# A change to a kernel

A Trainium2 kernel in raw Bass. Each change is traced through the code before it is run; then its result is given, and at the end why.

## The inputs

From the reference program:

~~~python
D_MODEL = 2048
BATCH = 1
SEQ = 512
DEPTH = 1
CHUNK = 64
HEAD_DIM = 64
SWA_Q_HEADS = D_MODEL // 128
SWA_KV_HEADS = SWA_Q_HEADS // 4
SWA_WINDOW = 128
SWA_WINDOW_CHUNKS = SWA_WINDOW // CHUNK
SB_HEADS = D_MODEL // 128
SB_BLOCK = 128
N_MEM = 256
X_HEADS = 4
X_HEAD_DIM = 128
FFN_HIDDEN = -(-8 * D_MODEL // 768) * 256
ROPE_THETA = 10000.0
NORM_EPS = 1e-6
NEG_INF = -1e30
SWA_Q_W = SWA_Q_HEADS * HEAD_DIM
SWA_KV_W = SWA_KV_HEADS * HEAD_DIM
SB_W = SB_HEADS * HEAD_DIM
IN_SPLITS = (SWA_Q_W, SWA_Q_W + SWA_KV_W, SWA_Q_W + 2 * SWA_KV_W,
             SWA_Q_W + 2 * SWA_KV_W + SB_W, SWA_Q_W + 2 * SWA_KV_W + 2 * SB_W)
IN_WIDTH = SWA_Q_W + 2 * SWA_KV_W + 3 * SB_W
kernel_name = "hybrid_swa_sink_stickbreaking_gated_block"
_drawn_inputs = setup_inputs
def setup_inputs(seed: int = 0) -> dict:
    key = jax.random.key(seed)
    ks = jax.random.split(key, 24)
    f32 = jnp.float32
    def w(k, shape, fan_in):
        return jax.random.normal(k, shape, f32) * (fan_in ** -0.5)
    def gain(k, shape):
        return 1.0 + 0.02 * jax.random.normal(k, shape, f32)
    x = jax.random.normal(ks[0], (BATCH, SEQ, D_MODEL), f32)
    mem = jax.random.normal(ks[1], (BATCH, N_MEM, D_MODEL), f32)
    offset = jax.random.randint(ks[2], (BATCH, 1), 0, 4096, dtype=jnp.int32)
    positions = (jnp.arange(SEQ, dtype=jnp.int32)[None, :] + offset).astype(jnp.int32)
    return {
        "x": x,
        "mem": mem,
        "positions": positions,
        "norm_mix_g": gain(ks[3], (DEPTH, D_MODEL)),
        "w_in": w(ks[4], (DEPTH, D_MODEL, IN_WIDTH), D_MODEL),
        "sinks": 0.5 * jax.random.normal(ks[5], (DEPTH, SWA_Q_HEADS), f32),
        "w_branch_a": w(ks[6], (DEPTH, SWA_Q_W, D_MODEL), SWA_Q_W),
        "w_branch_b": w(ks[7], (DEPTH, SB_W, D_MODEL), SB_W),
        "w_gate": w(ks[8], (DEPTH, D_MODEL, 2 * D_MODEL), D_MODEL),
        "b_gate": 0.02 * jax.random.normal(ks[9], (DEPTH, 2 * D_MODEL), f32),
        "w_out": w(ks[10], (DEPTH, D_MODEL, D_MODEL), D_MODEL),
        "norm_cross_g": gain(ks[11], (DEPTH, D_MODEL)),
        "norm_mem_g": gain(ks[12], (DEPTH, D_MODEL)),
        "w_xq": w(ks[13], (DEPTH, D_MODEL, X_HEADS * X_HEAD_DIM), D_MODEL),
        "w_xkv": w(ks[14], (DEPTH, D_MODEL, 2 * X_HEADS * X_HEAD_DIM), D_MODEL),
        "w_xo": w(ks[15], (DEPTH, X_HEADS * X_HEAD_DIM, D_MODEL), X_HEADS * X_HEAD_DIM),
        "norm_ffn_g": gain(ks[16], (DEPTH, D_MODEL)),
        "w_gu": w(ks[17], (DEPTH, D_MODEL, 2 * FFN_HIDDEN), D_MODEL),
        "w_down": w(ks[18], (DEPTH, FFN_HIDDEN, D_MODEL), FFN_HIDDEN),
        "final_norm_g": gain(ks[19], (D_MODEL,)),
    }
def setup_inputs(seed=0):
    import zlib
    import numpy as np
    out = dict(_drawn_inputs(seed))
    spreads = {}
    factors = {'norm_mix_g': 6.066,
     'sinks': 8.0,
     'b_gate': 8.0,
     'norm_cross_g': 8.0,
     'norm_mem_g': 8.0,
     'norm_ffn_g': 4.146,
     'final_norm_g': 2.915}
    for name, (base, spread) in spreads.items():
        noise = np.random.default_rng([zlib.crc32(name.encode()), seed]).standard_normal(out[name].shape)
        drawn = base * np.exp(spread * noise) if base else spread * noise
        out[name] = __import__('jax').numpy.asarray(drawn.astype(out[name].dtype))
    for name, factor in factors.items():
        out[name] = (out[name] * factor).astype(out[name].dtype)
    return out
~~~

## The kernel

This version passes the check below. Parts that the changes do not touch are left out, as marked.

~~~python
import numpy as np
from contextlib import ExitStack, contextmanager
import concourse.bass as bass
from concourse import mybir
P = 128
D = 2048
S = 512
KT = D // P
HD = 64
HALF = HD // 2
SWA_HEADS, SWA_KV = D // 128, D // 128 // 4
SWA_W, KV_W = SWA_HEADS * HD, SWA_KV * HD
# ... lines 13 to 17 left out
FFN = -(-8 * D // 768) * 256
UK = 8
RING = 4
AHEAD = RING - 1
GROUP = 4
GROUPS = FFN // P // GROUP
# ... lines 24 to 37 left out
DIRECT = 2
MIXES = (FFN // P - DIRECT) // 2
MIX_UNITS = 8
U_MIX = U_FFN + 4 * DIRECT
U_DOWN = U_MIX + MIX_UNITS * MIXES
# ... lines 43 to 54 left out
SH = S // 2
PIECES = [(m, slice(0, S)) for m in range(WHOLE)] + [(m, slice(SH * h, SH * (h + 1))) for h in range(2)
# ... lines 57 to 59 left out
SCALED = [(0, 0, 4), (0, 4, 8), (0, 8, 12), (0, 12, 16), (1, 0, 4), (1, 4, 8), (1, 8, 12), (1, 12, 14), (1, 14, 16)]
# ... lines 61 to 69 left out
ROPED_FOR = tuple(max(ROPED.index(f"q{2 * d + 1}"), ROPED.index(f"k{2 * d // 4}")) + 1 for d in range(DUOS))
ROTATED = ((3, 4), (5, 6), (8, 9))
SB_OFF = (0, 512, 1024, 896)
SB_LEN = tuple(S - P * j for j in range(QT))
SB_COLS = sum(SB_LEN)
ROUND = float(3 << 22)
TWO_PI = (6.28125, 0.0019350051879882812, float(2 * np.pi - 6.28125 - 0.0019350051879882812))
PI_DOWN = 3.1415925
MERGED_EARLY = 6
WARMING = 12
B11, B12, B21, B22 = ((slice(UK * k, UK * (k + 1)), slice(S // 2 * t, S // 2 * (t + 1)))
                      for k in range(2) for t in range(2))
# ... lines 82 to 92 stand in the diff
    def at(self, k=0):
        v = self.n + k
        for i, stride in self.loops:
            v = i * stride + v
        return v
    def add(self, k=1):
        self.n += k
@contextmanager
def repeat(eng, times, strides):
    with eng.Fori(0, times) as i:
        began = [(t, t.n, s) for t, s in strides]
# ... lines 104 to 110 left out
def block_kernel(nc, w, xT, xN, memT, params, rope_const, pos, out):
    F32, F32R, BF16, I32 = mybir.dt.float32, mybir.dt.float32r, mybir.dt.bfloat16, mybir.dt.int32
    ALU, ACT, AX = mybir.AluOpType, mybir.ActivationFunctionType, mybir.AxisListType
    ctx = ExitStack()
    with ctx:
        def sb(name, shape, dt, stack=ctx):
            return stack.enter_context(nc.sbuf_tensor(name, shape, dt))
        def sem(name):
            return ctx.enter_context(nc.semaphore(name))
# ... lines 120 to 132 left out
        over_lo, over_hi = (over[:, n, :, :] for n in range(2))
# ... lines 134 to 158 left out
        with ExitStack() as a:
            sb("place_of_t_hi", [P, KT, S], F32, a)
            cg = sb("cg", [P, 2, S], F32, a)
            cu = sb("cu", [P, 2, S], F32, a)
# ... lines 163 to 177 left out
            mem = sb("mem", [P, KT, NM], F32, a)
        with ExitStack() as a:
            kx = sb("kx", [P, XH, NM], F32, a)
            vx = sb("vx", [P, 2, XH * XD], F32, a)
            s_x = sb("s_x", [P, 4, NM], F32, a)
            pt_x = sb("pt_x", [P, 2, S], F32, a)
        gt, sg = cg[:, 0, :], cu[:, 0, :]
        va_t = tuple(pr[0][:, 4 * n:4 * n + 4, :].rearrange("p a b -> p (a b)") for n in range(2))
        pos_t = qa[:, 0:S]
        gate_b, gate_a = (scaled, vt), (pos_t, rb)
# ... lines 188 to 194 stand in the diff
        half_done = sem("half_done")
        acc_free = sem("acc_free")
        par_in, pos_in, mem_in = sem("par_in"), sem("pos_in"), sem("mem_in")
        x_in = [sem(f"x_in{n}") for n in range(KT // X_TILES)]
        const_ready = sem("const_ready")
        x_tokens_in = [sem(f"x_tokens_in{t}") for t in range(QT)]
        token_squared, diag_ready, rstd_in = sem("token_squared"), sem("diag_ready"), sem("rstd_in")
        h_hi, h_lo = sem("h_hi"), sem("h_lo")
        mg_hi, mg_lo = sem("mg_hi"), sem("mg_lo")
        mem_hi, mem_lo = sem("mem_hi"), sem("mem_lo")
# ... lines 205 to 212 left out
        o_hi_done = sem("o_hi_done")
        ps_free = sem("ps_free")
        qk_hi_done, qk_lo_done = sem("qk_hi_done"), sem("qk_lo_done")
        tr_done, v_hi_done, va_ready = sem("tr_done"), sem("v_hi_done"), sem("va_ready")
        sig_ready, mix_ready = sem("sig_ready"), sem("mix_ready")
        ang_ready, trig_ready = sem("ang_ready"), sem("trig_ready")
        rot_ready, qa_ready = sem("rot_ready"), sem("qa_ready")
        s_done, max_ready, exp_ready, prob_ready = (sem(n) for n in ("s_done", "max_ready", "exp_ready", "prob_ready"))
        ptr_done, pt_ready = sem("ptr_done"), sem("pt_ready")
        hid_hi, hid_lo = sem("hid_hi"), sem("hid_lo")
        gate_stored, up_stored = sem("gate_stored"), sem("up_stored")
        mix_in = [sem(f"mix_in{n}") for n in range(4)]
        gate_scaled, up_scaled, sig_made, hid_mixed = (sem(n) for n in ("gate_scaled", "up_scaled", "sig_made", "hid_mixed"))
        direct_out = sem("direct_out")
        hid_in = [sem(f"hid_in{n}") for n in range(2)]
        x_spilled = [sem(f"x_spilled{n}") for n in range(2)]
        x_back = [sem(f"x_back{n}") for n in range(KT // X_TILES)]
        x_gained, t_made, t_hi_done, t_lo_done = (sem(n) for n in ("x_gained", "t_made", "t_hi_done", "t_lo_done"))
        sums_made = sem("sums_made")
        gated, hid_made, products_read = sem("gated"), sem("hid_made"), sem("products_read")
        products_done = sem("products_done")
        gate_t = nc.dram_tensor("gate_t", (FFN // P // 2, P, 2, S), F32).ap()
        up_t = nc.dram_tensor("up_t", (FFN // P // 2, P, 2, S), F32).ap()
        x_spill = nc.dram_tensor("x_spill", (P, KT, S), F32).ap()
        piece_done, gained = sem("piece_done"), sem("gained")
        out_ready, stored = sem("out_ready"), sem("stored")
        act_step, dve_step = sem("act_step"), sem("dve_step")
# ... lines 240 to 259 left out
        def hid_tile(slot, k):
            return act_tile(UK + GROUP * slot + k)
        def mix_raw(n):
            if n % 4 >= 2:
                return (over_lo, over_hi)[n % 4 - 2][:, 0:UK, SH:S]
            return raw[:, 2 * (n % 4):2 * (n % 4) + 2, :].rearrange("p r (b c) -> p (r b) c", b=4)
        def mix_half(hi, n):
            if n % 3 == 0:
                return (wm_hi if hi else wm_lo)[:]
            ring = (w_hi if hi else w_lo)[:].rearrange("p r (b c) -> p (r b) c", b=4)
            return ring[:, 7 * (n % 3 - 1):7 * (n % 3), :]
        def hid_part(slot, b):
            return slice(UK + GROUP * slot + b, UK + GROUP * slot + b + 2)
        def sig_tmp(b):
            return (cg, cu)[b // 2][:]
        def bank(n, i):
            if i == 0:
# ... lines 277 to 282 stand in the diff
            rows, bank = slice(HD * n, HD * n + HD), slice(S * n, S * (n + 1))
            return (rows, slice(2 * d, 2 * d + 2), slice(2 * P * hf, 2 * P * (hf + 1))), (rows, bank)
        block = ctx.enter_context(nc.Block())
        @block.sync
        def _(sp):
            def weights(n):
                if n >= RING:
                    sp.wait_ge(lo_done, n - RING + 1)
                sp.dma_start(raw[:, n % RING, :], w[n, :, :]).then_inc(raw_in[n % RING], 16)
            def features(c):
                part = slice(X_TILES * c, X_TILES * (c + 1))
                sp.dma_start(x[:, part, :], xT[:, part, :]).then_inc(x_in[c], 16)
            def tokens(t):
                sp.dma_start(x_tokens[:, t, :], xN[:, t, :]).then_inc(x_tokens_in[t], 16)
# ... lines 297 to 314 left out
            def ring(first, end):
                with sp.Fori(first, end) as i:
                    for s in range(RING):
                        sp.wait_ge(lo_done, i * RING + (s - RING + 1))
                        sp.dma_start(raw[:, s, :], w[i * RING + s, :, :]).then_inc(raw_in[s], 16)
            ring(2, U_OUT // RING + 1)
            sp.wait_ge(unit_done, U_OUT)
            for n in range(U_OUT + RING, U_OUT + 2 * RING):
                for c in range(2 * (n % RING), 2 * (n % RING) + 2):
                    part = slice(X_TILES * c, X_TILES * (c + 1))
                    sp.dma_start(x[:, part, :], xT[:, part, :]).then_inc(x_in[c], 16)
                sp.wait_ge(lo_done, n - RING + 1)
                sp.dma_start(raw[:, n % RING, :], w[n, :, :]).then_inc(raw_in[n % RING], 16)
            sp.wait_ge(mix_ready, KT)
            sp.dma_start(mem[:], memT).then_inc(mem_in, 16)
            ring(U_OUT // RING + 2, U_XO // RING)
            def spill(c):
                part = slice(X_TILES * c, X_TILES * (c + 1))
                sp.wait_ge(acc_free, A_XO + X_TILES * (c + 1))
                sp.dma_start(x_spill[:, part, :], x[:, part, :]).then_inc(x_spilled[c // 2 % 2], 16)
# ... lines 335 to 337 left out
                    spill(n - U_XO - 7)
                if n == U_XO + 13:
                    spill(7)
                    break
            for n in range(U_XO + 14, U_MIX):
                weights(n)
            for n in range(MIX_UNITS * MIXES):
                if n == 2:
                    sp.wait_ge(unit_done, U_MIX - 1)
                elif n != 3:
# ... lines 348 to 360 stand in the diff
                sp.dma_start(x[:, part, :], x_spill[:, part, :]).then_inc(x_back[c], 16)
            def late_weights(n):
                sp.wait_ge(lo_done, U_DOWN - 3 if n < 2 else U_DOWN - 2 if n < 4 else U_DOWN + n - RING + 1)
                sp.dma_start(raw[:, n % RING, :], w[U_DOWN + n, :, :]).then_inc(raw_in[n % RING], 16)
            for n in range(4):
# ... lines 366 to 373 stand in the diff
            for c in range(4, 8):
                x_in_again(c)
            for n in range(5, UNITS - U_DOWN):
                late_weights(n)
                g, at = divmod(n - 5, KT // 2)
                if at == 0 and g and g + 1 < GROUPS:
                    sp.wait_ge(unit_done, U_DOWN + KT // 2 * g)
                    hidden_in(g + 1)
            for n, (h, first, end) in enumerate(SCALED):
                tiles_, cols = slice(first, end), slice(SH * h, SH * (h + 1))
                sp.wait_ge(out_ready, n + 1)
                sp.dma_start(out[tiles_, :, cols].rearrange("m p s -> p m s"), x[:, tiles_, cols]).then_inc(stored, 16)
            sp.wait_ge(stored, 16 * len(SCALED))
        @block.gpsimd
        def _(pool):
            step = Tally()
            def link(ins):
                ins.then_inc(sq_ready, 1)
                step.add()
                pool.wait_ge(sq_ready, step.at())
# ... lines 394 to 404 left out
            def squares(tile, tmp, total):
                link(nc.gpsimd.tensor_tensor(tmp, tile, tile, ALU.mult))
# ... lines 407 to 423 left out
                    .then_inc(cross_summed, 1)
                pool.wait_ge(cross_summed, m + 1)
            for n in range(MIX_UNITS * MIXES):
                part = mix_raw(n)
                pool.wait_ge(mix_in[n % 4], 16 * (n // 4 + 1))
                link(nc.gpsimd.tensor_tensor(part[:, 4, :], part[:, 0, :], part[:, 1, :], ALU.subtract))
                link(nc.gpsimd.tensor_tensor(part[:, 5:7, :], part[:, 0:5:4, :],
                                             part[:, 3:4, :].broadcast_to([P, 2, 2 * P]), ALU.add))
                nc.gpsimd.tensor_tensor(part[:, 7, :], part[:, 2, :], part[:, 6, :], ALU.subtract).then_inc(sums_made, 1)
            for g in range(1, GROUPS):
# ... lines 434 to 440 stand in the diff
        @block.scalar
        def _(act):
            act.dma_start(par[:], params).then_inc(par_in, 16)
            hd, step, pair, out_no, tr = Tally(), Tally(), Tally(), Tally(), Tally()
            def link(ins):
                ins.then_inc(act_step, 1)
                step.add()
                act.wait_ge(act_step, step.at())
            converted = Tally()
            def convert(ahead=RING - 1):
                s = converted.n % RING
                loop = [(i, st // RING) for i, st in converted.loops]
                turn = converted.n // RING + 1 - (MIX_UNITS * MIXES // RING if converted.n >= U_DOWN else 0)
                for i, st in loop:
                    turn = i * st + turn
                act.wait_ge(raw_in[s], turn * 16)
                if converted.loops or converted.n >= RING:
                    act.wait_ge(unit_done, converted.at(-ahead))
                nc.scalar.activation(w_hi[:, s, :], raw[:, s, :], ACT.Copy).then_inc(hi_done, 1)
                converted.add()
            def units(n=1):
                for _ in range(n):
                    convert()
# ... lines 464 to 468 left out
            convert()
# ... lines 470 to 556 left out
            def gates(gate_tiles, first, merge=lambda first, n: None):
                def turn(m):
                    units(2)
                    out_no.add(2)
                    for b in range(2):
                        units(2)
                        sigmoid(gate_tiles[b], m + (b + 2 + first))
# ... lines 564 to 598 left out
            swa = Tally()
# ... lines 600 to 656 left out
            def merged_high(first, n):
                act.wait_ge(unit_done, U_OUT - 2)
                for m in range(first, first + n):
# ... lines 660 to 669 left out
            for half, dst in ((0, act_hi), (1, act2_hi)):
                with repeat(act, 2, [(converted, 4), (out_no, 4)]) as i:
                    for b in range(4):
                        units()
                        x_high(dst[:, i * 4 + b, :], i * 4 + (b + UK * half), G_CROSS)
            act.wait_ge(unit_done, U_X)
            act.wait_ge(mem_in, 16)
            def mem_high(first, n):
                for m in range(first, first + n):
# ... lines 679 to 744 left out
            def store_gate(p):
                act.dma_start(gate_t[p, :, :, :], cg[:]).then_inc(gate_stored, 16)
            def store_up(p):
                act.dma_start(up_t[p, :, :, :], cu[:]).then_inc(up_stored, 16)
            def direct_copy(dst):
                act.wait_ge(unit_done, U_FFN + 2 * (out_no.n - A_FFN + 1))
                out_no.add()
                nc.scalar.activation(dst, acc[(out_no.n - 1) % 2][:], ACT.Copy).then_inc(acc_free, 1)
            def hidden_high(slot, b):
                part = hid_part(slot, b)
                act.wait_ge(hid_mixed, mixed_no.at(1))
                mixed_no.add()
# ... lines 757 to 767 stand in the diff
            x_gain([*range(4), *range(UK, UK + 4)])
            act.wait_ge(x_spilled[1], 64)
            x_gain([*range(4, UK), *range(UK + 4, KT)])
            act.wait_ge(cross_summed, KT)
            direct_copy(cg[:, 0, :])
            units()
            std(4, ps[0], rstd, S)
            nc.scalar.preload_act_table_set("sigmoid_and_others")
            mixed_high(0)
            units()
            mixed_high(1)
            units()
            direct_copy(cu[:, 0, :])
            units()
            mix_convert()
            direct_copy(cg[:, 1, :])
            mix_convert()
            direct_copy(cu[:, 1, :])
            act.wait_ge(acc_free, A_DOWN)
            store_gate(0)
# ... lines 788 to 797 stand in the diff
                    act.wait_ge(products_read, READ_STEPS * (2 * p - 1))
# ... lines 799 to 807 stand in the diff
                    convert(2)
# ... lines 809 to 815 stand in the diff
                    store_up(p)
                if not last:
                    mix_convert(2)
            def group(slot):
                units(2)
                sigmoid_high(slot, 0)
                units(2)
                sigmoid_high(slot, 2)
                units()
                hidden_high(slot, 0)
# ... lines 826 to 838 left out
            def final_std(h):
                cols = slice(SH * h, SH * (h + 1))
# ... lines 841 to 843 left out
            with repeat(act, (GROUPS - 1) // 2, [(converted, KT), (mixed_no, 4), (sig_no, 4)]):
# ... lines 845 to 857 left out
        def _(dve):
            hd, step, pair, out_no, tr, sig = Tally(), Tally(), Tally(), Tally(), Tally(), Tally()
            converted, swa, hid = Tally(), Tally(), Tally()
            def link(ins):
                ins.then_inc(dve_step, 1)
                step.add()
                dve.wait_ge(dve_step, step.at())
            def units(n=1):
                for _ in range(n):
                    s = converted.n % RING
                    dve.wait_ge(hi_done, converted.at(1))
                    nc.vector.tensor_tensor(w_lo[:, s, :], raw[:, s, :], f(w_hi[:, s, :]), ALU.subtract)\
                        .then_inc(lo_done, 1)
                    converted.add()
# ... lines 872 to 875 left out
            unit = Tally()
# ... lines 877 to 880 left out
            def scale_out(dst, k=2):
                unit.add(k)
                dve.wait_ge(unit_done, unit.at())
                nc.vector.tensor_tensor(dst, output()[:], rstd[:], ALU.mult).then_inc(acc_free, 1)
# ... lines 885 to 889 left out
            h = Tally()
            def x_low(dst, hi, m, gain):
                dve.wait_ge(h_hi, h.at(1))
                nc.vector.scalar_tensor_tensor(dst, x[:, m, :], par[:, bass.ds(m + gain, 1)], f(hi),
                                               ALU.mult, ALU.subtract).then_inc(h_lo, 1)
# ... lines 895 to 905 left out
            for t in range(QT):
                last = nc.vector.tensor_scalar(diag[:, P * t:P * (t + 1)], ident[:], token_stat[:, 2, t:t + 1], None,
                                               ALU.mult)
            last.then_inc(diag_ready, 1)
            units(2)
            def z_out(n):
                dve.wait_ge(z_done, hd.at(1 + n))
                nc.vector.scalar_tensor_tensor(zb[n][:], ps[n][:, 0:SB_COLS], HD ** -0.5, sb_mask[:],
                                               ALU.mult, ALU.add).then_inc(zb_ready, 1)
# ... lines 915 to 918 left out
            def running_sum(n):
                dve.wait_ge(p_ready, hd.at(1 + n))
                for at, length in zip(SB_OFF, SB_LEN):
                    cols = slice(at, at + length)
                    last = nc.vector.tensor_tensor_scan(pf[n][:, cols], ones[:, 0:1].broadcast_to([P, length]),
                                                        pf[n][:, cols], 0.0, ALU.mult, ALU.add)
# ... lines 925 to 936 left out
            qk = Tally()
# ... lines 938 to 990 left out
            nc.vector.tensor_tensor(scaled[:], ps[1][:, 0:S], rstd[:], ALU.mult).then_inc(acc_free, 1)
# ... lines 992 to 1004 left out
            mixed = Tally()
            def gates(gate_tiles, first_pass):
                def branches(m, last=False):
                    for b in range(2):
# ... lines 1009 to 1017 left out
                        nc.vector.tensor_tensor(dst if first_pass else g, output()[:], g, ALU.mult)\
# ... lines 1019 to 1041 left out
            def merged_low(first, n):
                for m in range(first, first + n):
# ... lines 1044 to 1049 left out
            link(nc.vector.tensor_scalar(sin_t[:], sin_t[:], rc[:, 0:1], None, ALU.mult))
            link(nc.vector.tensor_scalar(pos_t, sin_t[:], 1 / (2 * np.pi), None, ALU.mult))
            link(nc.vector.tensor_scalar(pos_t, pos_t, ROUND, None, ALU.add))
            link(nc.vector.tensor_scalar(pos_t, pos_t, -ROUND, None, ALU.add))
            for c in TWO_PI:
                link(nc.vector.scalar_tensor_tensor(sin_t[:], pos_t, -c, sin_t[:], ALU.mult, ALU.add))
            link(nc.vector.tensor_scalar(cos_t[:], sin_t[:], np.pi / 2, None, ALU.add))
            link(nc.vector.tensor_scalar(pos_t, cos_t[:], np.pi, -2 * np.pi, ALU.is_gt, ALU.mult))
# ... lines 1058 to 1060 left out
            def rope(r):
# ... lines 1062 to 1072 left out
                link(nc.vector.tensor_tensor(dst, chunks(output()), chunks(cos_t), ALU.mult))
                nc.vector.tensor_tensor(rb[:], rb[:], sin_t[:], ALU.mult).then_inc(acc_free, 1)
# ... lines 1075 to 1080 left out
            def swa_max(d, hf):
# ... lines 1082 to 1087 left out
                for n in range(2):
                    sink = SINK + 2 * d + n
                    last = nc.vector.tensor_scalar(st[:, 0, 4 * n:4 * n + 4], st[:, 0, 4 * n:4 * n + 4],
                                                   HD ** -0.5, par[:, sink:sink + 1], ALU.mult, ALU.max)
                link(last)
                link(nc.vector.tensor_scalar(st[:, 1, :], st[:, 0, :], -1.0, None, ALU.mult))
# ... lines 1094 to 1098 left out
            def swa_prob(d, hf):
# ... lines 1100 to 1103 left out
                nc.vector.tensor_tensor(pr[hf][:], ps[hf][:, 0:2 * S].rearrange("p (b k) -> p b k", b=8),
                                        st[:, 5, :].unsqueeze(2).broadcast_to([P, 8, P]), ALU.mult)\
# ... lines 1106 to 1120 left out
            link(nc.vector.scalar_tensor_tensor(sin_t[:], sin_t[:], rc[:, 1:2], rstd[:], ALU.mult, ALU.mult))
            link(nc.vector.tensor_tensor(cos_t[:], cos_t[:], rstd[:], ALU.mult))
# ... lines 1123 to 1173 left out
            for half, hi, lo in ((0, act_hi, act_lo), (1, act2_hi, act2_lo)):
                with repeat(dve, 2, [(converted, 4), (unit, 4), (out_no, 4), (h, 4)]) as i:
                    for b in range(4):
# ... lines 1177 to 1179 left out
                        add_out(i * 4 + (b + UK * half))
                        x_low(lo[:, i * 4 + b, :], hi[:, i * 4 + b, :], i * 4 + (b + UK * half), G_CROSS)
            def mem_low(first, n):
                for m in range(first, first + n):
                    dve.wait_ge(mem_hi, m + 1)
                    nc.vector.scalar_tensor_tensor(mem_lo_v[:, m, :], mem[:, m, :], par[:, G_MEM + m:G_MEM + m + 1],
                                                   f(mem_hi_v[:, m, :]), ALU.mult, ALU.subtract).then_inc(mem_lo, 1)
# ... lines 1187 to 1193 left out
            def kv_out(dst):
                unit.add(2)
                dve.wait_ge(unit_done, unit.at())
                nc.vector.tensor_tensor(dst, output()[:, 0:NM], mem_stat[:], ALU.mult).then_inc(acc_free, 1)
# ... lines 1198 to 1205 left out
            def x_max(n):
# ... lines 1207 to 1209 left out
                nc.vector.tensor_scalar(stat_x[:, 1, :], stat_x[:, 0, :], -XD ** -0.5, None, ALU.mult)\
                    .then_inc(max_ready, 1)
            def x_prob(n):
                dve.wait_ge(exp_ready, swa.at(1))
                link(nc.vector.reciprocal(stat_x[:, 0, :], stat_x[:, 2, :]))
                nc.vector.tensor_tensor(s_x[:], s_x[:], stat_x[:, 0, :].unsqueeze(2).broadcast_to([P, 4, NM]),
                                        ALU.mult).then_inc(prob_ready, 1)
# ... lines 1217 to 1259 left out
            half = Tally(KT // 2)
            def mixed_sums(c):
                b11, b12, b21, b22 = (x[:, UK * k + 4 * c:UK * k + 4 * c + 4, SH * t:SH * (t + 1)]
# ... lines 1263 to 1273 left out
            def mix_low(n=1):
                for _ in range(n):
                    i = converted.n - U_MIX
                    dve.wait_ge(hi_done, converted.n + 1)
                    nc.vector.tensor_tensor(mix_half(False, i), mix_raw(i)[:, 1:8, :], f(mix_half(True, i)),
                                            ALU.subtract).then_inc(lo_done, 1)
                    converted.add()
            def hidden_low(slot, b):
                part = hid_part(slot, b)
                dve.wait_ge(hid_hi, hid.at(1))
                nc.vector.tensor_tensor(act_lo[:, part, :], over_lo[:, part, :], f(act_hi[:, part, :]), ALU.subtract)\
                    .then_inc(hid_lo, 1)
                hid.add()
            def read_products(g, dst, between=lambda: None):
                n = g % 2
                out = blocks(dst[:])
                def freed(ins):
# ... lines 1291 to 1293 left out
                def half(i, h):
                    return bank(n, i)[:, SH * h:SH * (h + 1)]
                def added(to, base, product, told=link):
                    link(nc.vector.tensor_tensor(to, product(1), base, ALU.add))
                    told(nc.vector.tensor_tensor(to, product(0), to, ALU.add))
                both_tiles = [P, 2, SH]
                dve.wait_ge(products_done, len(TOLD) * g + 1)
                link(nc.vector.tensor_copy(out[:, 1, :], half(0, 1)))
                link(nc.vector.tensor_tensor(out[:, 1, :], half(0, 0), out[:, 1, :], ALU.add))
                dve.wait_ge(products_done, len(TOLD) * g + 2)
                added(out[:, 0:4:3, :], out[:, 1:2, :].broadcast_to(both_tiles), lambda h: two_banks(0, h), freed)
                dve.wait_ge(products_done, len(TOLD) * g + 3)
# ... lines 1306 to 1315 stand in the diff
                if 1 <= i < ALL_DONE - 1 and i != FIRST_DONE - 1:
                    dve.wait_ge(squared, i + 1)
                    if i > 1:
                        dve.wait_ge(squares_added, i - 1 - (i >= FIRST_DONE))
                    cols = PIECES[i][1]
                    nc.vector.tensor_tensor(sq_sum[:, cols], sq_sum[:, cols], square_tmp[i % 2][:, cols], ALU.add)\
                        .then_inc(squares_added, 1)
            def add_piece(i):
                m, cols = PIECES[i]
                dve.wait_ge(piece_done, i - WHOLE + 1)
# ... lines 1326 to 1328 left out
                nc.vector.tensor_tensor(x[:, m, cols], x[:, m, cols], src[:, 0:SH], ALU.add).then_inc(acc_free, 1)
                add_final_square(i - 1)
            def final_rstd(h):
                cols = slice(SH * h, SH * (h + 1))
# ... lines 1333 to 1335 left out
            def final_scale(n):
                h, first, end = SCALED[n]
                tiles_, cols = slice(first, end), slice(SH * h, SH * (h + 1))
                last = max(i for i, (m, part) in enumerate(PIECES) if first <= m < end
                           and part in (slice(0, S), cols))
                dve.wait_ge(gained, last + 1)
                nc.vector.tensor_tensor(x[:, tiles_, cols], x[:, tiles_, cols],
                                        rstd[:, cols].unsqueeze(1).broadcast_to([P, end - first, SH]), ALU.mult)\
                    .then_inc(out_ready, 1)
            def down(m, last=False, first=False, between=lambda: None):
                if not (first and m == 0):
                    units()
                if first:
                    dve.wait_ge(x_back[m // X_TILES], 16)
                dve.wait_ge(half_done, half.at(1))
                add_out(m)
                if last:
                    add_final_square(m - 1)
                between()
                dve.wait_ge(unit_done, unit.at(1))
                add_out(m + 1)
                if last:
                    add_final_square(m)
                unit.add()
                half.add()
                if first and m == 0:
                    units()
            units()
            mixed_sums(0)
            units()
            mixed_sums(1)
            units()
            mixed_low(0)
            units()
            mixed_low(1)
            units()
            unit.add(4 * DIRECT)
            out_no.add(2 * DIRECT)
            mix_low()
# ... lines 1375 to 1406 stand in the diff
                def times_rstd(over_, b, told):
                    tiles_ = over_[:, hid_part(slot, b), :]
                    nc.vector.tensor_tensor(tiles_, tiles_, both, ALU.mult).then_inc(told, 1)
                def next_group(n):
                    if n == 1:
                        dve.wait_ge(hid_in[slot], arrived[slot].at(64))
                        arrived[slot].add(64)
                    if n in (1, 3):
                        times_rstd(over_lo, n - 1, gate_scaled)
                    elif n in (2, 4):
                        times_rstd(over_hi, n - 2, up_scaled)
# ... lines 1418 to 1424 stand in the diff
            middle(1, True)
            middle(0)
            with repeat(dve, (GROUPS - 3) // 2, per_group):
                middle(1)
                middle(0)
            for n in range(WHOLE // 2):
                down(2 * n, last=True)
            for i in range(WHOLE, FIRST_DONE + 1):
                if i == WHOLE + 2:
                    units()
                add_piece(i)
# ... lines 1436 to 1446 left out
        def _(pe):
            u, out_no, hd, tr, swa = Tally(), Tally(), Tally(), Tally(), Tally()
            half, hid = Tally(), Tally()
# ... lines 1450 to 1467 left out
            def two_outputs(ready=None, value=None, tile=act2_tile, banks=None):
                s = u.n % RING
                pe.wait_ge(lo_done, u.at(1))
                order = [(n, k) for n in range(2) for k in range(GROUP)]
                if ready:
                    pe.wait_ge(ready, value)
                    order.remove((0, GROUP - 1))
                    order.insert(GROUP + 1, (0, GROUP - 1))
                dst = {}
                for n, k in order:
# ... lines 1478 to 1481 left out
                    if ready and (n, k) == (0, GROUP - 1):
                        pe.wait_ge(ready, value + 1)
                    ah, al = tile(k)
                    wh, wl = (t[:, s, P * (GROUP * n + k):P * (GROUP * n + k + 1)] for t in (w_hi, w_lo))
                    nc.tensor.matmul(dst[n], wh, ah, start=k == 0, stop=False)
                    nc.tensor.matmul(dst[n], wh, al, start=False, stop=False)
                    last = nc.tensor.matmul(dst[n], wl, ah, start=False, stop=k == GROUP - 1)
                    if k == GROUP - 1:
# ... lines 1490 to 1531 left out
            v_out_no = Tally(4)
# ... lines 1533 to 1538 left out
            def sb_last():
# ... lines 1540 to 1544 left out
                unit(dst, first, True, False)
# ... lines 1546 to 1551 left out
            def sb_body():
# ... lines 1553 to 1557 left out
                unit(dst, first, True, False)
# ... lines 1559 to 1563 left out
                unit(dst, first, True, False)
# ... lines 1565 to 1568 left out
            first, second = ([act_tile(UK * n + k) for k in range(UK)] for n in range(2))
# ... lines 1570 to 1657 left out
            fill = Tally()
            def filler():
                if fill.n % 2 == 0:
                    fill_dst.append(output()[:])
                unit(fill_dst[-1], second if fill.n % 2 else first, fill.n % 2 == 0, fill.n % 2 == 1)
# ... lines 1663 to 1676 left out
            assert fill.n == sum(FILLERS)
# ... lines 1678 to 1685 left out
            for b in range(4):
                unit(output()[:], first, True, True, (lambda k: (mg_lo, k + 1)) if b == 0 else None)
# ... lines 1688 to 1759 left out
            def mix_unit(g, c):
# ... lines 1761 to 1763 left out
                for at, (w_block, kind, (ks, toks)) in enumerate(PRODUCTS):
                    dst = bank(g % 2, at)
                    if c == 0 and g and at in FREED_BY:
                        pe.wait_ge(products_read, READ_STEPS * (g - 1) + FREED_BY[at])
# ... lines 1768 to 1771 left out
                    for j in range(2):
                        last = nc.tensor.matmul(dst[:, SH:S], lo[:, w_block, P * j:P * (j + 1)],
                                                src[:, 1, ks.start + 2 * c + j, toks], start=False,
                                                stop=c == 3 and j == 1)
                    if c == 3 and at in TOLD:
                        last.then_inc(products_done, 1)
                last.then_inc(unit_done, 1)
                u.add()
            def mix_groups():
                for g in range(2 * MIXES):
# ... lines 1782 to 1785 left out
            def down(slot, value, last=False, banks=None):
                pe.wait_ge(hid_lo, value)
                two_outputs(tile=lambda k: hid_tile(slot, k), banks=banks)
                for _ in range((WHOLE if last else KT) // 2 - 1):
                    two_outputs(tile=lambda k: hid_tile(slot, k))
            def final_stat(h):
                cols = slice(SH * h, SH * (h + 1))
# ... lines 1793 to 1798 left out
            def pieces():
                for i in range(WHOLE, ALL_DONE):
# ... lines 1801 to 1813 left out
                    for k in range(GROUP):
                        ah, al = (t[:, cols] for t in hid_tile((GROUPS - 1) % 2, k))
                        wh, wl = (t[:, s, P * (GROUP * b + k):P * (GROUP * b + k + 1)] for t in (w_hi, w_lo))
                        nc.tensor.matmul(dst[:, 0:SH], wh, ah, start=k == 0, stop=False)
                        nc.tensor.matmul(dst[:, 0:SH], wh, al, start=False, stop=False)
                        last = nc.tensor.matmul(dst[:, 0:SH], wl, ah, start=False, stop=k == GROUP - 1)
# ... lines 1820 to 1829 left out
            split = Tally(2)
            down(0, split.at(), banks=(READ_STEPS * (2 * MIXES - 2) + 1, READ_STEPS * (2 * MIXES - 1) + 1))
            split.add(2)
            with repeat(pe, (GROUPS - 3) // 2, [(u, KT), (out_no, 2 * KT), (split, 4)]):
                for slot in (1, 0):
                    down(slot, split.at())
                    split.add(2)
            down(1, split.at())
            split.add(2)
            down(0, split.at(), last=True)
# ... lines 1840 to 1850 left out
def quarters(first, second):
    lower, upper = ([m[D // 2 * k:D // 2 * (k + 1)].reshape(UK // 2, 2, P, P) for m in (first, second)]
# ... lines 1853 to 1860 left out
def gates_and_branches(w_gate, w_branch):
    gates, branches = ([stream(columns(w, m)) for m in range(KT)] for w in (w_gate, w_branch))
    parts = gates[:2]
    for m in range(0, KT, 2):
        parts += branches[m:m + 2] + gates[m + 2:m + 4]
    return parts
def weight_stream(w_in, w_gate, w_a, w_b, w_out, w_xq, w_xkv, w_xo, w_gu, w_down):
# ... lines 1868 to 1870 left out
    parts = [stream(columns(m, 0))[n:n + 1] for n in range(2) for m in (qb, kb, vb)]
    parts += [stream(columns(m, p)) for p in range(1, PAIRS) for m in (qb, kb, vb)]
    parts += gates_and_branches(w_gate[:, D:], w_b)
    parts += [stream(columns(va, 0)), stream(columns(va, 1))]
    parts += [stream(columns({"k": ka, "q": qa}[name[0]], int(name[1]))) for name in ROPED]
    parts += gates_and_branches(w_gate[:, :D], w_a)
    parts += [stream(w_out, True), stream(w_xq[:, :XD]), stream(w_xkv), stream(w_xq[:, XD:]), stream(w_xo)]
    for t in range(DIRECT):
        parts += [stream(columns(w_gu, t)), stream(columns(w_gu, FFN // P + t))]
    for t in range(DIRECT, FFN // P, 2):
        parts += [quarters(columns(w_gu, at + t), columns(w_gu, at + t + 1)) for at in (0, FFN // P)]
    width = GROUP * P
    rows = w_down.reshape(FFN // P // 2, 2 * P, D)[ORDER].reshape(FFN, D)
    parts += [stream(rows[width * g:width * (g + 1)]) for g in range(GROUPS)]
    return np.concatenate(parts)
# ... lines 1886 to 1917 left out
~~~

## The check

Each version is built for the chip and then run in the instruction-level simulator with its race detector on. The run must end, and the outputs must be finite and agree with the reference within bounds. A version can fail by a data race, a semaphore race, a deadlock, NaN or inf, wrong values, a read of memory that it has not written, or a refusal by the build. The simulator fills memory that was never written with NaN and refuses most reads of bytes that still belong to an earlier tile.

## Change 1, to the kernel above

~~~diff
--- before.py
+++ after.py
@@ -82,11 +82,12 @@
 T2, T1, T4, T3 = B11, B12, B21, B22
 W11, W12, W22, S3, S1, S2, S4 = range(7)
 PRODUCTS = ((W11, "b", B11), (W12, "b", B21), (S2, "t", T2), (S1, "t", T1), (S3, "t", T3), (S4, "b", B22), (W22, "t", T4))
-READ_STEPS = 4
-FREED_BY = {1: 1, 3: 2, 5: 3, 6: 4}
-TOLD = (0, 2, 4, 5)
-INLINE = 2
-ORDER = [*range(1, MIXES + 1), 0]
+READ_STEPS = 3
+FREED_BY = {1: 1, 3: 2, 5: 3}
+TOLD = (0, 2, 4)
+INLINE = 10, 11
+ORDER = [*INLINE, *(p for p in range(1, MIXES + 1) if p not in INLINE), 0]
+UPS_STORED = [1 + sum(q not in INLINE for q in range(1, p + 1)) for p in range(MIXES + 1)]
 class Tally:
     def __init__(self, n=0):
         self.n, self.loops = n, []
@@ -188,7 +189,8 @@
         diag = sq_sum
         square_tmp = (gt, sg)
         acc = [ctx.enter_context(nc.psum_tensor(f"acc{n}", [P, S], F32)) for n in range(2)]
-        ps = [ctx.enter_context(nc.psum_tensor(f"ps{n}", [P, 3 * S], F32)) for n in range(2)]
+        both_ps = ctx.enter_context(nc.psum_tensor("ps", [P, 6 * S], F32))
+        ps = [both_ps[:, 3 * S * n:3 * S * (n + 1)] for n in range(2)]
         raw_in = [sem(f"raw_in{n}") for n in range(RING)]
         hi_done, lo_done = sem("hi_done"), sem("lo_done")
         unit_done = sem("unit_done")
@@ -277,6 +279,8 @@
                 return acc[n][:]
             t, b = ((0, 0), (0, 1), (1, 0), (1, 1), (0, 2), (1, 2))[i - 1]
             return ps[t][:, S * b:S * (b + 1)]
+        def last_two(h):
+            return both_ps[:].rearrange("p (a s) -> p a s", a=2)[:, :, 2 * S + SH * h:2 * S + SH * (h + 1)]
         def two_banks(t, h):
             return ps[t][:, 0:2 * S].rearrange("p (a s) -> p a s", a=2)[:, :, SH * h:SH * (h + 1)]
         def swa_rows(d, hf, n):
@@ -348,13 +352,13 @@
                     sp.wait_ge(lo_done, U_MIX + (-2, 0)[n] if n < 2 else U_MIX + n - 3)
                 sp.dma_start(mix_raw(n)[:, 0:4, :], w[U_MIX + n, :, :].rearrange("p (b c) -> p b c", b=4))\
                     .then_inc(mix_in[n % 4], 16)
-            def hidden_in(g):
-                for b in range(0, GROUP, 2):
+            def hidden_in(g, parts=range(0, GROUP, 2)):
+                for b in parts:
                     p = ORDER[2 * g + b // 2]
                     sp.wait_ge(gate_stored, 16 * (p + 1))
                     sp.dma_start(over_lo[:, hid_part(g % 2, b), :], gate_t[p, :, :, :]).then_inc(hid_in[g % 2], 16)
                     if g:
-                        sp.wait_ge(up_stored, 16 * (p - INLINE + 1 if p else 1))
+                        sp.wait_ge(up_stored, 16 * UPS_STORED[p])
                         sp.dma_start(over_hi[:, hid_part(g % 2, b), :], up_t[p, :, :, :]).then_inc(hid_in[g % 2], 16)
             def x_in_again(c):
                 part = slice(X_TILES * c, X_TILES * (c + 1))
@@ -366,8 +370,8 @@
                 late_weights(n)
             for c in range(4):
                 sp.wait_ge(unit_done, U_DOWN - 3 + c)
-                if c == 1:
-                    hidden_in(0)
+                if c < 2:
+                    hidden_in(0, [2 * c])
                 x_in_again(c)
             hidden_in(1)
             late_weights(4)
@@ -434,7 +438,7 @@
                 for b in range(0, GROUP, 2):
                     tiles_ = hid_part(g % 2, b)
                     hidden = over_lo[:, tiles_, :]
-                    pool.wait_ge(sig_made, INLINE + 2 * (g - 1) + b // 2 + 1)
+                    pool.wait_ge(sig_made, len(INLINE) + 2 * (g - 1) + b // 2 + 1)
                     link(nc.gpsimd.tensor_tensor(hidden, hidden, sig_tmp(b), ALU.mult))
                     pool.wait_ge(up_scaled, 2 * (g - 1) + b // 2 + 1)
                     nc.gpsimd.tensor_tensor(hidden, hidden, over_hi[:, tiles_, :], ALU.mult).then_inc(hid_mixed, 1)
@@ -757,11 +761,11 @@
                 nc.scalar.activation(act_hi[:, part, :], over_lo[:, part, :], ACT.Copy).then_inc(hid_hi, 1)
             def sigmoid_high(slot, b):
                 act.wait_ge(gate_stored, 16 * (MIXES + 1))
-                act.wait_ge(up_stored, 16 * (MIXES - INLINE + 1))
+                act.wait_ge(up_stored, 16 * UPS_STORED[MIXES])
                 act.wait_ge(gate_scaled, sig_no.at(1))
                 nc.scalar.activation(sig_tmp(b), over_lo[:, hid_part(slot, b), :], ACT.Sigmoid).then_inc(sig_made, 1)
                 sig_no.add()
-            mixed_no, sig_no = Tally(), Tally(INLINE)
+            mixed_no, sig_no = Tally(), Tally(len(INLINE))
             units()
             act.wait_ge(h_lo, 3 * KT)
             act.wait_ge(x_spilled[0], 64)
@@ -788,10 +792,10 @@
             store_up(0)
             mix_convert(3)
             for p in range(1, MIXES + 1):
-                inline, last = p <= INLINE, p == MIXES
+                inline, last = p in INLINE, p == MIXES
                 mix_convert()
                 if inline:
-                    act.wait_ge(gate_scaled, p)
+                    act.wait_ge(gate_scaled, INLINE.index(p) + 1)
                     nc.scalar.activation(cu[:], cg[:], ACT.Sigmoid).then_inc(sig_made, 1)
                 mix_convert()
                 if not inline:
@@ -799,9 +803,10 @@
                     store_gate(p)
                 if last:
                     mix_convert()
-                    convert(1)
-                    act.wait_ge(hid_in[0], 32)
                     for b in range(0, GROUP, 2):
+                        if b:
+                            convert(1)
+                        act.wait_ge(hid_in[0], 8 * b + 16)
                         nc.scalar.activation(act_hi[:, hid_part(0, b), :], over_lo[:, hid_part(0, b), :], ACT.Copy)\
                             .then_inc(hid_hi, 1)
                     convert(1)
@@ -809,7 +814,7 @@
                 else:
                     mix_convert(4)
                 if inline:
-                    act.wait_ge(hid_made, p)
+                    act.wait_ge(hid_made, INLINE.index(p) + 1)
                     store_gate(p)
                 else:
                     act.wait_ge(products_read, READ_STEPS * 2 * p)
@@ -1306,10 +1311,8 @@
                 added(out[:, 1:3, :], out[:, 3:4, :].broadcast_to(both_tiles), lambda h: two_banks(1, h))
                 added(out[:, 3, :], out[:, 2, :], lambda h: half(3, h), freed)
                 between()
-                dve.wait_ge(products_done, len(TOLD) * g + 4)
-                added(out[:, 1, :], out[:, 1, :], lambda h: half(5, h), freed)
                 dve.wait_ge(unit_done, U_MIX + 4 * (g + 1))
-                added(out[:, 2, :], out[:, 2, :], lambda h: half(6, h), freed)
+                added(out[:, 1:3, :], out[:, 1:3, :], last_two, freed)
             read = Tally()
             both = rstd[:].unsqueeze(1).broadcast_to([P, 2, S])
             def add_final_square(i):
@@ -1375,32 +1378,33 @@
             rstd_of(4, rstd, S)
             mix_low(4)
             for p in range(1, MIXES + 1):
-                inline, last = p <= INLINE, p == MIXES
+                inline, last = p in INLINE, p == MIXES
                 dve.wait_ge(gate_stored, 16 * p)
                 read_products(2 * p - 2, cg)
                 mix_low()
                 if inline:
-                    dve.wait_ge(up_stored, 16)
+                    dve.wait_ge(up_stored, 16 * UPS_STORED[p - 1])
                     nc.vector.tensor_tensor(cg[:], cg[:], both, ALU.mult).then_inc(gate_scaled, 1)
                 mix_low()
                 if inline:
-                    dve.wait_ge(sig_made, p)
+                    dve.wait_ge(sig_made, INLINE.index(p) + 1)
                     link(nc.vector.tensor_tensor(cg[:], cg[:], cu[:], ALU.mult))
-                    link(nc.vector.tensor_tensor(cg[:], cg[:], both, ALU.mult))
                 mix_low()
                 if last:
+                    hidden_low(0, 0)
                     units()
-                    hidden_low(0, 0)
                     hidden_low(0, 2)
                 else:
                     mix_low()
-                dve.wait_ge(up_stored, 16 * (max(0, p - INLINE - 1) + 1))
+                dve.wait_ge(up_stored, 16 * UPS_STORED[p - 1])
                 read_products(2 * p - 1, cu, units if last else lambda: None)
                 if inline:
-                    nc.vector.tensor_tensor(cg[:], cg[:], cu[:], ALU.mult).then_inc(hid_made, 1)
-                if last:
-                    units()
-                else:
+                    mix_low()
+                    link(nc.vector.tensor_tensor(cg[:], cg[:], cu[:], ALU.mult))
+                    mix_low()
+                    nc.vector.tensor_tensor(cg[:], cg[:], both, ALU.mult).then_inc(hid_made, 1)
+                    mix_low(2)
+                elif not last:
                     mix_low(4)
             unit.add(MIX_UNITS * MIXES)
             def middle(slot, first=False):
@@ -1418,7 +1422,7 @@
                     elif n in (5, 6):
                         hidden_low(slot, 2 * (n - 5))
                 for n in range(KT // 2):
-                    down(2 * n, first=first, between=lambda: next_group(n))
+                    down(2 * n, first=first, between=units if first and n == 0 else lambda: next_group(n))
             arrived = Tally(32), Tally()
             per_group = [(converted, KT), (unit, KT), (out_no, 2 * KT), (half, KT), (hid, GROUP), (arrived[0], 64),
                          (arrived[1], 64)]
~~~

### Trace

1. Hunks in order:
   - Constants: READ_STEPS 4→3, FREED_BY and TOLD lose product 5/6 entries, INLINE becomes pairs 10 and 11, ORDER is rebuilt, UPS_STORED is added.
   - PSUM: `ps0`, `ps1` become slices of one `both_ps`; `last_two(h)` is added.
   - Sync queue: `hidden_in` takes `parts`; its up wait uses UPS_STORED; group 0's two loads are issued at c=0 and c=1 on `hid_in[0]`.
   - GpSimd: offset `len(INLINE)` for `sig_made`.
   - ScalarE: `up_stored` totals, INLINE index waits, and a per-part wait `hid_in[0] >= 8 * b + 16` with a `convert(1)` between parts.
   - VectorE: `read_products` joins its last two sums; the inline multiplies and low conversions move; the first `down` gets `between=units`.

2. Counts. FFN = 22·256 = 5632, so 44 tiles, GROUPS = 11, MIXES = 21. ORDER = [10, 11, 1..9, 12..21, 0], 22 entries for 11 groups of two. `store_up` runs for p=0 and the 19 non-inline p. UPS_STORED gives [0]=1, [9]=[10]=[11]=10, [12]=11, [21]=20. `16 * UPS_STORED[MIXES]` = 320 = 16·20 stores. For p=0 it is 16, the first store. The weight order uses the same ORDER, so `w_down` rows follow the tiles. These agree.

3. PSUM layout. `acc` takes 2 banks and `both_ps` 6·512·4 B = 12 KiB, 6 banks, 8 in all. `last_two(0)` covers columns 1024..1279 and 2560..2815, which are `ps[0]` bank 2 and `ps[1]` bank 2, the banks of products 5 and 6. The old sums were product 5 into `out[:, 1, :]` and product 6 into `out[:, 2, :]`; the new one has the same pairing, shape [P, 2, 256]. VectorE gets one PSUM input and one SBUF input, which the Trainium skill's PSUM page permits. The `ps` uses shown only slice, then sometimes rearrange; an access pattern takes both. `std`'s body is left out.

4. Could PE overwrite a bank still being read? Steps told per group are now three: banks 1,2; banks 3,4; banks 5,6. For group g, PE waits `READ_STEPS * (g - 1) + FREED_BY[at]`: g=1 waits 1, 2, 3 at products 1, 3, 5; g=41 waits 121, 122, 123. Product 6 follows 5 on PE, and 5 waited for the joint read. `products_done` steps are 3g+1..3g+3 for TOLD (0, 2, 4), matching the reader's three waits; 5 and 6 are covered by `unit_done >= U_MIX + 4 * (g + 1)`. ScalarE's waits of 3·(2p−1) and 3·2p are group totals, and PE's `down` waits of 121 and 124 follow the `acc` reads. This closes.

5. Inline pairs, p=10 and p=11. Before ScalarE writes the sigmoid into `cu`, VectorE waits `up_stored` 160, the tenth and latest up store, then increments `gate_scaled`; ScalarE waits 1, then 2. `cg * cu` is linked before `read_products` rewrites `cu`. `hid_made` now follows the sixth `mix_low` of the trip. ScalarE converts 1+1+4 = 6 in that trip before its `hid_made` wait, so the sixth is supplied and no cycle arises. The product still holds rstd twice: once before the sigmoid, once at the end.

6. Last trip, conversions. ScalarE makes 5 + 20·8 + 3 = 168 mix conversions, all of 8·21, before the `hid_in[0]` waits. VectorE's printed lows give three in the last trip, all before `hidden_low(0, 0)`. The removed trailing `units()` reappears as the first `down`'s `between`; `next_group(0)` did nothing, so one unit is moved, not lost.

7. Does the earlier load at c=0 overwrite something PE reads? It writes `over_lo` tiles 8 and 9 after `unit_done >= U_DOWN - 3`, that is after unit c=0 of the last group; b=2 writes tiles 10 and 11 after c=1. A mix unit reads tiles `ks.start + 2 * c + j`: 8, 9 at c=0 and 10, 11 at c=1 for the lower half. Whichever tensor `src` is, the split follows that index. `mix_raw` uses only tiles 0..7 of `over_lo`.

8. Is ScalarE's wait tied to its own load? The issuing lines are `if c < 2: hidden_in(0, [2 * c])`, each with `.then_inc(hid_in[g % 2], 16)`. Both DMAs increment `hid_in[0]`. The reader is
   `act.wait_ge(hid_in[0], 8 * b + 16)`, so 16 for b=0 and 32 for b=2.
   The removed line was `act.wait_ge(hid_in[0], 32)`, the total of both. The Trainium skill's DMA page says that a DMA's increment of 16 arrives as separate steps from engines that finish independently, that completion is not FIFO per issuing queue, and that two DMAs in flight on one semaphore can fill each other's count. So 16 identifies the first load only if the second cannot start before ScalarE has passed the wait, or before the first has landed.

9. What holds the second load? Between the two stand `x_in_again(0)`, with its own semaphore `x_back[0]`, and `wait_ge(unit_done, U_DOWN - 2)`, then `gate_stored >= 16 * 12`, met long before. The queue never waits on `hid_in[0]` or `hid_hi`.
   Does `unit_done` U_DOWN−2 depend on ScalarE's wait? That count needs unit c=1 of group 41. By step 6 its weights are converted before the `hid_in` wait. Its PSUM banks need `products_read` up to 123, group 40, which VectorE completes in `read_products(2 * p - 2, cg)` at the start of the trip, before `hidden_low(0, 0)`. PE therefore runs c=0 and c=1 without anything from ScalarE's wait.

10. Consequence: with ScalarE at `>= 16`, the first load may have posted, say, 12 of 16 and the second 4. The wait passes with part of `over_lo[:, 8:10, :]` unlanded. Increments of either DMA can meet the wait. Other printed waits avoid this: `raw_in`, `mix_in` and `x_back` are split by slot, `x_spilled[n]` is awaited at its total of 64, and VectorE's `hid_in[slot]` wait at `arrived[slot].at(64)` is a group total (32 + 64 = 96 for slot 0's first).

11. Could the ordinary timing hide it? One mix unit and the `x` reload separate the issues, so the values may well come out right in one run. The missing order remains on every schedule, and a detector that checks which increments can satisfy a wait sees it. A detector that took loads of one queue as finishing in order would not.

12. Forecast: the count tables, PSUM sharing and inline moves close. The open fault is the wait at 16 on `hid_in[0]` while a second, unordered DMA increments the same semaphore. It should surface as a semaphore race, ahead of any data race on `over_lo` tiles 8 and 9 or any wrong value following from it.

Verdict before the run: it fails with a semaphore race (chance of passing: 22 in 100).

### Result

The version failed with a semaphore race.

~~~text
SemaphoreRace: Activation (I-4278) waits for semaphore $186 hid_in0 >= 16, which can be met by SP (I-578) (incremented it to 16) and also by SP (I-582) (incremented it to 32): on hardware the wait may pass after either.
~~~

## Trying a fix

Steps 8 to 10 found it. I-4278 is ScalarE's `8 * b + 16` wait at b=0; I-578 and I-582 are the loads at c=0 and c=1. The second load must start after the first's 16 increments; a queue wait supplies that.

~~~diff
--- before.py
+++ after.py
@@ -371,4 +371,6 @@
             for c in range(4):
                 sp.wait_ge(unit_done, U_DOWN - 3 + c)
+                if c == 1:
+                    sp.wait_ge(hid_in[0], 16)
                 if c < 2:
                     hidden_in(0, [2 * c])
~~~

The second load's increments now follow all 16 that ScalarE's first wait counts, and the waits at 32 and 96 keep their totals. The sync queue waits only for its own earlier load, which needs nothing issued later, so no cycle arises. The risk is a fault that this race hid, in the moved conversions or in the left-out lines; the counts and tile splits traced above make that less likely than a pass. Chance of passing: 84 in 100.

The patched version passed the check.

The run confirms that the added wait closes the race and that no second fault showed; the patched version was not run on a chip. The fault is cured with more order than needed: the two loads write different tiles but can no longer overlap. The fix's "must start after the first's 16 increments" is too strict: an order after ScalarE's first wait would also be safe, and with a semaphore for each load neither order is needed. The moved conversions were not tested alone.

## Why change 1 failed

For a wait for at least a count, an uncounted increment is safe when it is ordered after the wait or after the counted increments; the second load's had neither order. The DMA page of the Trainium skill gives the reason: engines finish independently. Before the change, the next increments, from `hidden_in(2)`, followed `down` units that need `hid_lo`, downstream of ScalarE's wait. On a chip ScalarE could copy partly unlanded `over_lo` tiles; not run.

The trace in hindsight. The forecast was right, and by the real cause. Steps 8 to 10 decided it, and they hold. The recount agrees: 22 ORDER entries, 20 up stores, 168 mix conversions, bank waits 121 to 124, and 96 for slot 0's first `arrived`. The result settles step 11's doubt: the checker does not take loads of one queue as finishing in order. Step 3 left the body of `std` open; the patched version passed without touching `both_ps` or its slices.

To carry over. When a wait for the total of several DMAs is split into partial waits, check whether a later DMA on the same semaphore can start before the partial wait has passed and before the earlier DMA has landed; if it can, the partial count does not identify the earlier load.
